# A change to a kernel

A Trainium2 kernel in raw Bass. Each change is traced through the code before it is run; then its result is given, and at the end why.

## The inputs

From the reference program:

~~~python
D_MODEL = 1024
BATCH = 1
SEQ = 256
DEPTH = 2
HEAD_DIM = 64
NSA_Q_HEADS = 6
NSA_KV_HEADS = 2
NSA_HPG = NSA_Q_HEADS // NSA_KV_HEADS
NSA_WIDTH = NSA_Q_HEADS * HEAD_DIM
N_BRANCH = 3
NSA_KV_COLS = N_BRANCH * 2 * NSA_KV_HEADS * HEAD_DIM
CMP_BLOCK = 32
CMP_STRIDE = 16
CMP_HIDDEN = 64
SEL_BLOCK = 64
SEL_TOP_N = 16
WINDOW = 512
FORCE_SCORE = 1.0e4
GLA_HEADS = 6
GLA_DK = 32
GLA_DV = 64
GLA_WIDTH = GLA_HEADS * GLA_DV
GLA_GATE_RANK = 16
GLA_GATE_NORM = 16.0
GLA_CHUNK = 64
POOL_WINDOWS = (2, 4, 8, 16)
POOL_GROUPS = 4
POOL_GROUP = 64
POOL_WIDTH = POOL_GROUPS * POOL_GROUP
MIX_WIDTH = NSA_WIDTH + GLA_WIDTH + POOL_WIDTH
SPLIT_SIZES = (NSA_WIDTH, NSA_KV_COLS, NSA_Q_HEADS * N_BRANCH,
               GLA_HEADS * GLA_DK, GLA_HEADS * GLA_DK, GLA_WIDTH, GLA_GATE_RANK, GLA_WIDTH,
               POOL_WIDTH)
P_IN = sum(SPLIT_SIZES)
D_FF = 4 * D_MODEL
ROPE_THETA = 500000.0
ROPE_DIM = HEAD_DIM // 4
Q_BLOCK = 128
SEL_Q_BLOCK = 32
LN_EPS = 1e-5
CONV_A = 4
def setup_inputs(seed=0):
    out = dict(first_inputs(seed))
    for name, value in second_inputs(seed + 1).items():
        if name != "x":
            out[name + "_2"] = value
    return out
def setup_inputs(seed=0):
    import zlib
    import numpy as np
    out = dict(_drawn_inputs(seed))
    spreads = {}
    factors = {'gla_b_gate': 8.0,
     'gla_norm_g': 8.0,
     'pool_scale': 8.0,
     'l0_lru_b_a_2': 39.829,
     'l0_lru_b_x_2': 8.0,
     'l0_ffn_conv_b_2': 5.399,
     'l1_ssm_conv_b_2': 7.753,
     'l1_ffn_conv_b_2': 8.0,
     'cmp_pos': 4.088}
    for name, (base, spread) in spreads.items():
        noise = np.random.default_rng([zlib.crc32(name.encode()), seed]).standard_normal(out[name].shape)
        drawn = base * np.exp(spread * noise) if base else spread * noise
        out[name] = __import__('jax').numpy.asarray(drawn.astype(out[name].dtype))
    for name, factor in factors.items():
        out[name] = (out[name] * factor).astype(out[name].dtype)
    return out
~~~

## The kernel

This version passes the check below. Parts that the changes do not touch are left out, as marked.

~~~python
from contextlib import ExitStack
import numpy as np
import concourse.bass as bass
from concourse import mybir
P = 128
F32 = mybir.dt.float32
F16 = mybir.dt.float16
BF16 = mybir.dt.bfloat16
ALU = mybir.AluOpType
ACT = mybir.ActivationFunctionType
AX_X = mybir.AxisListType.X
D = 1024
KT = D // P
S = 256
DEPTH = 2
META = 16
T = S + META
HD = 64
NSA_J = 3
CMP_N, CMP_BLOCK, CMP_STRIDE = 15, 32, 16
# ... lines 21 to 41 left out
W_SCALE = 256.0
# ... lines 43 to 127 left out
def plan_stream():
# ... lines 129 to 136 left out
    for kind, name, *rest in stream_items():
# ... lines 138 to 141 left out
        while i < len(widths):
            pair = [i]
# ... lines 144 to 214 left out
def constants():
# ... lines 216 to 242 left out
    last = CMP_STRIDE * np.arange(CMP_N) + CMP_BLOCK - 1
# ... lines 244 to 270 left out
    put("eps", np.tile([LN_EPS, RMS_EPS], (P, 1)))
    return c
def two_stacks(nc, stream, small, params, consts, x_t, meta_t, out_t):
# ... lines 274 to 284 left out
    with ExitStack() as ctx:
# ... lines 286 to 295 left out
        h_all = sb("h", KT * T).rearrange("p (k t) -> p k t", t=T)
        u_all = sb("u", KT * T).rearrange("p (k t) -> p k t", t=T)
        m_all = sb("m", KT * T).rearrange("p (k t) -> p k t", t=T)
        sq_all = sb("sq", KT * T).rearrange("p (k t) -> p k t", t=T)
        rstd = sb("rstd", T)
        lnv = sb("lnv", 48)
        root = sb("root", T)
        power = sb("power", T)
        ARENA = 21700
        arena = sb("arena", ARENA)
        psum = ctx.enter_context(nc.psum_tensor("psum", [P, 8, 512], F32))
        def bank(b, lo=0, hi=512, rows=slice(0, P)):
            return psum[rows, b, lo:hi]
# ... lines 309 to 323 left out
        def pcol(name, i, rows=slice(0, P)):
            return par[rows, PAR[name] + i:PAR[name] + i + 1]
        ident = C("ident", 0, P)
        tri16 = C("tri16", 0, P // 2).bitcast(BF16)
        h1 = h_all[:, :, META:T]
        eps_ln, eps_rms = C("eps", 0, 1), C("eps", 1, 2)
        def over(ap, n):
            return ap.unsqueeze(1).to_broadcast([ap.shape[0], n] + list(ap.shape[1:]))
# ... lines 332 to 416 left out
        sq_ready, sums_done = sem("sq_ready"), sem("sums_done")
        mean_done, shift_done, shifted, ln_acc = sem("mean_done"), sem("shift_done"), sem("shifted"), sem("ln_acc")
        ln_scaled = sem("ln_scaled")
        weighted, post_acc, weighted_sums = sem("weighted"), sem("post_acc"), sem("weighted_sums")
        mean_ready, centred, ln_var, power_ready, root_ready = sem("mean_ready"), sem("centred"), sem("ln_var"), sem("power_ready"), sem("root_ready")
        u_ready, h2_ready, h3_ready, first_out = sem("u_ready"), sem("h2_ready"), sem("h3_ready"), sem("first_out")
# ... lines 423 to 453 left out
        class Tell:
            def __init__(self, eng, chain):
                self.eng, self.chain, self.counts, self.last = eng, chain, {}, None
            def __call__(self, ins, sem=None, value=None, n=1):
                sem = self.chain if sem is None else sem
                ins.then_inc(sem, n)
                self.counts[sem.name] = self.counts.get(sem.name, 0) + n
                self.last = (sem, self.counts[sem.name] if value is None else value)
            def settle(self):
                self.eng.wait_ge(*self.last)
# ... lines 464 to 489 left out
        def _(sp):
# ... lines 491 to 494 left out
            sp.dma_start(h1, x_t).then_inc(x_in, 16)
            load(0)
            load(1)
            sp.dma_start(h_all[:, :, 0:META], meta_t).then_inc(tables_in, 16)
# ... lines 499 to 505 left out
            for k in range(0, KT, 2):
                sp.wait_ge(h2_ready, KT // 2 * 3 + k + 2)
                sp.dma_start(out_t[:, k:k + 2, :], h1[:, k:k + 2, :]).then_inc(out_stored, 16)
            sp.wait_ge(out_stored, 16 * (KT // 2))
        @block.tensor
        def _(pe):
# ... lines 512 to 522 left out
            def tile(name, step, k, j, rhs, n):
                prod = products[name]
                slot, pair, k0, _ = step
# ... lines 526 to 549 left out
            def product(name, rhs, ready, n, after=None, late=None, order=None, pairs=2, begun=0):
# ... lines 551 to 561 left out
                for step in steps[ahead:]:
                    i, pair, k0, ks = step
# ... lines 564 to 579 left out
            def mean_of(b, x, n, start, stop):
                return pe.matmul(bank(b, 0, n), C("mean", 0, P), x, start=start, stop=stop)
            def layer_norm(name, m):
                first = products[name]["first"]
                def shift(j):
                    if j == (2 if m % 2 == 0 else 1):
                        pe.wait_ge(*evac_value(first))
                        mean_of(5, m_all[:, 0, 0:S], S, True, True).then_inc(shift_done, 1)
                def sums(t):
                    pe.wait_ge(*evac_value(first + t))
                    mean_of(5, m_all[:, t, 0:S], S, False, False)
                    pe.wait_ge(sq_ready, squares_of(m) + t + 1)
                    mean_of(4, sq_all[:, t, 0:S], S, False, False)
                def late():
                    pe.wait_ge(ln_acc, m + 1)
                    mean_of(5, root[:, 0:S], S, True, False)
                    mean_of(4, sq_all[:, 0, 0:S], S, True, False)
                    for t in range(added_up(m), KT - 2):
                        sums(t)
                def finish():
                    for t in (KT - 2, KT - 1):
                        pe.wait_ge(*evac_value(first + t))
                        mm = mean_of(5, m_all[:, t, 0:S], S, False, t == KT - 1)
                    mm.then_inc(mean_done, 1)
                    for t in (KT - 2, KT - 1):
                        pe.wait_ge(sq_ready, squares_of(m) + t + 1)
                        mm = mean_of(4, sq_all[:, t, 0:S], S, False, t == KT - 1)
                    mm.then_inc(sums_done, 1)
                return shift, late, finish
            def first_layer(l):
# ... lines 610 to 861 left out
                shift, late, finish = layer_norm(f"out1_{l}", 2 * l)
                product(f"out1_{l}", lambda k: (g_hi[:, k, :], g_lo[:, k, :]), lambda k: pe.wait_ge(x_ready, 8 * (3 * l + 1) + OUT1_ORDER.index(k) + 1), S, shift, late, OUT1_ORDER, pairs=1)
                finish()
                product(f"up1_{l}", x_at, operand_ready(3 * l + 2), S)
                shift, late, finish = layer_norm(f"down1_{l}", 2 * l + 1)
                product(f"down1_{l}", lambda k: (f1_hi[:, k, :], f1_lo[:, k, :]), lambda k: pe.wait_ge(f_ready, FT1 * l + k + 1), S, shift, late)
                finish()
            def pre_norm():
# ... lines 870 to 876 stand in the diff
                pe.wait_ge(post_acc, gathered_of(n) + KT - 3)
                mean_of(4, sq_all[:, 0, tokens], count(tokens), True, False)
                if n < 7:
                    mean_of(5, u_all[:, 0, tokens], count(tokens), True, False)
                    mean_of(6, u_all[:, 2, tokens], count(tokens), True, False)
            def post_norm(name, n):
                first, tokens = products[name]["first"], tokens_of(n)
                for t in (KT - 2, KT - 1):
                    last = t == KT - 1
                    pe.wait_ge(sq_ready, squares_of(4 + n) + t + 1)
                    mm = mean_of(4, sq_all[:, t, tokens], count(tokens), False, last)
                    if last:
                        mm.then_inc(sums_done, 1)
                    if n < 7:
                        pe.wait_ge(post_acc, gathered_of(n) + t)
                        mean_of(5, u_all[:, 1 if last else 5, tokens], count(tokens), False, last)
                        pe.wait_ge(*evac_value(first + t))
                        mm = mean_of(6, u_all[:, t - 3, tokens], count(tokens), False, last)
                        if last:
# ... lines 896 to 1048 left out
            def first_chunk():
# ... lines 1050 to 1053 left out
                pe.matmul(bank(2), C("mean", 0, P, slice(0, 32)), cs_diag, start=True, stop=True).then_inc(cs_spread, SSM_G)
# ... lines 1055 to 1063 left out
            def mamba():
# ... lines 1065 to 1130 left out
                for g in range(SSM_G):
                    pe.wait_ge(zy_sq, g + 1)
                    for i in range(2):
                        mm = pe.matmul(bank(g, 0, count(late)), C("mean", 0, P), (u_all if g < 4 else m_all)[:, 2 * (g % 4) + i, late], start=(i == 0), stop=(i == 1))
# ... lines 1135 to 1138 left out
            for l in range(DEPTH):
                first_layer(l)
            pre_norm()
# ... lines 1142 to 1150 left out
        def _(act):
# ... lines 1152 to 1154 left out
            def evacuate(dst, g, n, func=ACT.Copy, rows=slice(0, P), scale=1.0):
                done(g)
                tell(act.activation(dst, bank(BANK[g], 0, n, rows), func, scale=scale / W_SCALE), *evac_value(g))
            def high_part(i, half=None):
                if i >= len(slots):
                    return
                w, at, off = slots[i]["width"], (i % SPLIT) * SLOT, (i % RAW) * SLOT
                if half is not None:
                    w //= 2
                    at, off = at + half * w, off + half * w
                freed_by_pe(act, i - SPLIT)
                if i >= SPLIT:
                    act.wait_ge(split_ready, i - SPLIT + 1)
                act.wait_ge(slot_full[i % RAW], 16 * (i // RAW + 1))
                tell(act.activation(high[:, at:at + w], raw[:, off:off + w], ACT.Copy, scale=W_SCALE), high_ready if half != 0 else None)
            def product(name, evac, hold=False):
                for n, (i, tiles) in enumerate(ready_steps(name)):
                    for t in tiles:
                        evac(t)
                    if n == 1 and not name.startswith("out1"):
                        high_part(i - 1 + SPLIT)
                    if (n or name.startswith("out1")) and not (hold and i == products[name]["steps"][-1][0]):
                        high_part(i + SPLIT)
                return i + SPLIT
            def single_tile(name, j, dst, n):
                evacuate(dst, products[name]["first"] + j, n)
                if j:
                    high_part(products[name]["steps"][(j - 1) // 2][0] + SPLIT, (j - 1) % 2)
            def high_x(src, dst=x_hi, wait=None, tiles=range(KT)):
                for k in tiles:
# ... lines 1185 to 1194 stand in the diff
                def squares(lo, hi):
                    act.wait_ge(*evac_value(first + hi - 1))
                    tell(act.activation(sq_all[:, lo:hi, 0:S], m_all[:, lo:hi, 0:S], ACT.Square), sq_ready, n=hi - lo)
                def behind(t):
                    if t == 3:
                        act.wait_ge(shifted, m + 1)
                        squares(0, 4)
                    if t == 5:
                        squares(4, 6)
                held = product(name, behind, hold=True)
# ... lines 1205 to 1218 stand in the diff
                def evac(t):
                    j = IN1_NTH[t]
                    rows = slice(0, widths[j])
                    if T_OG <= t < T_OG + 3:
                        done(first + j)
                        tell(act.activation(og_tanh[:, t - T_OG, :], bank(BANK[first + j], 0, S), ACT.Tanh, scale=0.5 / W_SCALE), og_ready)
                        evacuate(p1[:, t, :], first + j, S)
                    elif T_Q <= t < T_Q + NSA_J:
                        evacuate(p1[:, t, :], first + j, S, scale=float(HD) ** -0.5)
# ... lines 1228 to 1232 left out
                def give(n):
                    high_part(steps[n][0] + SPLIT)
                def compression(which):
                    high_part(matrices[f"cmp_{l}_{which}"] + SPLIT)
                base = 6 * l
                def exps(p):
# ... lines 1239 to 1242 left out
                    for g in range(2):
                        for b in range(2):
                            n = 2 * g + b
                            ins = act.activation(e_pair[q][:, g, b, 0:nk], bank(6 + g, b * nk, b * nk + nk), ACT.Exp,
                                                 bias=nm[:, q, n:n + 1], accum_out=nm[:, q, 4 + n:5 + n])
# ... lines 1248 to 1272 left out
                tell(act.activation(gk_l, gk_l, ACT.Exp, scale=-1.0))
                evac(T_GV)
                tell.settle()
                tell(act.activation(gk_l, gk_l, ACT.Ln, bias=1.0), gk_logged)
                act.wait_ge(gates_turned, l + 1)
                tell(act.activation(gates_t, shaped(bank(3, 0, 36), 2, 18), ACT.Exp, scale=-1.0), gates_exped)
# ... lines 1279 to 1283 left out
                act.activation(ep, bc, ACT.Exp, scale=1.0 / 16.0)
                act.activation(en, bc, ACT.Exp, scale=-1.0 / 16.0)
                tell(act.activation(gk_x, gk_l, ACT.Exp, scale=1.0 / 16.0), decays_ready)
# ... lines 1287 to 1306 left out
                tell(act.activation(o_sq, gmix[:, 3:6, :], ACT.Square), o_squared)
# ... lines 1308 to 1310 left out
                act.activation(o_rs[:, 0:2, :], shaped(bank(4), 2, S), ACT.Ln, bias=eps_rms)
                tell(act.activation(o_rs[:, 2, :], bank(5, 0, S), ACT.Ln, bias=eps_rms))
                tell.settle()
                tell(act.activation(o_rs, o_rs, ACT.Exp, scale=-0.5), o_rstd)
# ... lines 1315 to 1327 left out
                tell(act.activation(hid_tanh[:, :, 0:CMP_N], hid_tanh[:, :, 0:CMP_N], ACT.Tanh, scale=GELU_ROOT), hid_ready)
# ... lines 1329 to 1333 left out
                for g in range(2):
                    r = slice(g * HD, g * HD + HD)
                    act.activation(kc[r, 0:CMP_N], bank(4 + g, 0, CMP_N, r), ACT.Copy, scale=0.5)
                    ins = act.activation(vc[0:CMP_N, g, :], bank(4 + g, 64, 64 + HD, slice(0, CMP_N)), ACT.Copy, scale=0.5)
# ... lines 1338 to 1343 left out
                tell(act.activation(sc[:, :, 0:CMP_N], sc[:, :, 0:CMP_N], ACT.Exp), cmp_exped)
# ... lines 1345 to 1355 left out
                for g in range(4):
                    r = slice(64 * (g % 2), 64 * (g % 2) + 64)
                    tell(act.activation(gmix[r, 6 + g // 2, :], bank(6, (g // 2) * S, (g // 2) * S + S, r), ACT.Identity,
                                        scale=pcol(f"pool_scale{l}", g // 2, r)), pool_mixed)
# ... lines 1360 to 1363 left out
                high_x(gmix, g_hi, lambda k: act.wait_ge(gla_mixed, 3 * l + k - 2), (5,))
                copy_out(5)
                high_x(gmix, g_hi, lambda k: act.wait_ge(nsa_ready, 3 * l + k + 1), range(3))
                layer_norm(f"out1_{l}", 2 * l, 1, l)
                up = products[f"up1_{l}"]["first"]
                def relu(t):
                    if t >= 4:
# ... lines 1371 to 1387 stand in the diff
                act.preload_act_table_set("natural_log_exp_and_others")
                def evac(t):
                    g = first + t
                    done(g)
                    tell(act.activation(sq_all[:, t, tokens], bank(BANK[g], 0, wide), ACT.Square, scale=1.0 / W_SCALE), sq_ready)
                    ins = act.activation(m_all[:, t, tokens], bank(BANK[g], 0, wide), ACT.Identity, scale=pcol(weight, t))
                    if n == 7:
# ... lines 1395 to 1399 left out
                    tell(act.activation(u_all[:, 2 + t if t < 6 else t - 3, tokens], bank(BANK[g], 0, wide), ACT.Square, scale=pcol(weight, t)), *evac_value(g))
                held = product(name, evac, hold=True)
                act.wait_ge(sums_done, 2 * DEPTH + 1 + (n + 1) // 2)
                inverse_root(rstd[:, tokens], bank(4, 0, wide), eps_rms)
                high_part(held)
                if n < 7:
                    act.wait_ge(power_ready, 1 + (n + 1) // 2)
                    inverse_root(root[:, tokens], power[:, tokens], eps_rms)
            def second_ffn(l):
# ... lines 1409 to 1413 left out
                def last_tap(t):
# ... lines 1415 to 1419 left out
                    tell(act.activation(buf[:, i % GATED, 0:outputs], bank(BANK[g], ahead, ahead + outputs), ACT.Identity, scale=pcol(f"ffn_w{l}", 2 * 2 * FT2 + t),
                                        bias=pcol(f"ffn_b{l}", t)), conv_acc)
# ... lines 1422 to 1426 left out
            def griffin():
                first, steps = products["in_g"]["first"], products["in_g"]["steps"]
                def give(n):
                    high_part(steps[n][0] + SPLIT)
                def give_lru(half):
                    high_part(matrices[f"lru_{half}"] + SPLIT)
                def conv(i):
                    g = first + XR[i]
                    done(g)
                    tell(act.activation(xr[:, i, :], bank(BANK[g], 0, T), ACT.Identity, scale=pcol("lru_w", 24 + i), bias=pcol("lru_b", i)), conv_acc)
                def query(i):
                    g = first + GQ[i]
                    done(g)
                    act.activation(kv_t[:, 2, META * i:META * i + META], bank(BANK[g], 2 * P, T), ACT.Copy, scale=float(HD) ** -0.5 / W_SCALE)
                    evacuate(qt[:, i, :], g, T, scale=float(HD) ** -0.5)
                def gate(i):
                    evacuate(gg[:, i, :], first + GG[i], T)
                def recurrence_gates(lo, hi):
                    for nth in range(lo, hi):
                        n = LRU_ORDER[nth]
                        act.wait_ge(lru_done, nth + 1)
                        dst = (rg if n < 8 else ig)[:, n % 8, :]
                        tell(act.activation(dst, bank(LRU_BANKS[nth], 0, T), ACT.Tanh, bias=pcol("lru_ba" if n < 8 else "lru_bx", n % 8),
                                            scale=0.5 / W_SCALE), lru_gated)
                def decays(half):
                    i = slice(4 * half, 4 * half + 4)
                    act.wait_ge(lru_log, half + 1)
                    act.activation(a_sc[:, i, 1:T], la[:, i, 1:T], ACT.Exp)
                    act.activation(th[:, i, :], la[:, i, :], ACT.Tanh, scale=-1.0)
                    tell(act.activation(sq_all[:, i, :], la[:, i, :], ACT.Exp, scale=2.0), lru_exp)
# ... lines 1457 to 1474 left out
                def mixed_high(u):
                    act.wait_ge(sw_pv, u + 1)
                    dst, src = swa_mixed(yb_hi, u)
# ... lines 1478 to 1565 left out
            def mamba():
# ... lines 1567 to 1579 left out
                def evac(t):
# ... lines 1581 to 1583 left out
                    if i == 8:
                        act.wait_ge(cs_ready, 1)
                        tell(act.activation(dts[0:32, 4, :], dts[0:32, 4, :], ACT.Exp, scale=-1.0), ssd_end)
                    done(g)
                    tell(act.activation(xbc[:, i, :], bank(BANK[g], 0, T), ACT.Identity, scale=pcol("ssm_w", 96 + i), bias=pcol("ssm_b", i)), conv_acc)
# ... lines 1589 to 1595 left out
                act.activation(dtt[0:META, 0], shaped(bank(7, 0, 96, slice(0, META)), 3, 32), ACT.Copy)
                tell(act.activation(dtt[:, 1:3], shaped(bank(7, 96, 288), 2, 3, 32), ACT.Copy), dtt_ready)
                for ci, (t0, n) in enumerate(CHUNKS):
# ... lines 1599 to 1606 left out
                    if ci == 0:
                        act.wait_ge(seg_ready, SSM_G)
                        tell(act.activation(seg_all[0:n], seg_all[0:n], ACT.Exp), ssd_exp, n=SSM_G)
                        continue
                    for g in range(SSM_G):
                        q = 8 * ci + g
                        if ci:
# ... lines 1614 to 1617 left out
                            act.activation(e2[:, q % 2], shaped(bank(2 + q % 2), 4, P), ACT.Exp)
                        act.wait_ge(seg_ready, q + 1)
                        s = seg[0:n, q % 2, :, 0:n]
                        tell(act.activation(s, s, ACT.Exp), ssd_exp)
# ... lines 1622 to 1624 left out
                high_part(products["in_z"]["steps"][-1][0] + SPLIT, 1)
# ... lines 1626 to 1628 left out
                for g in range(SSM_G):
                    act.wait_ge(zy_ready, g + 1)
                    dst = (u_all if g < 4 else m_all)[:, 2 * (g % 4):2 * (g % 4) + 2, late]
                    tell(act.activation(dst, xbc[:, 2 * g:2 * g + 2, late], ACT.Square), zy_sq)
# ... lines 1633 to 1635 left out
                for g in range(SSM_G):
                    act.wait_ge(zy_sums, g + 1)
                    tell(act.activation(g_rs[:, g, late], bank(g, 0, count(late)), ACT.Ln, bias=eps_rms, scale=float(D) / 256.0))
                tell.settle()
                for g in (0, SSM_G // 2):
                    part = g_rs[:, g:g + SSM_G // 2, late]
                    tell(act.activation(part, part, ACT.Exp, scale=-0.5), zy_rstd, n=SSM_G // 2)
                for g in range(SSM_G):
                    high_y(g)
                out_product("out_m", 5, "mix_post1")
            act.wait_ge(x_in, 16)
            high_x(h1)
            for i in range(SPLIT):
                high_part(i)
# ... lines 1650 to 1657 stand in the diff
            pre_norm(4)
            mamba()
            pre_norm(6)
            second_ffn(1)
        @block.vector
        def _(dve):
            tell = Tell(dve, dve_chain)
            def low_part(i, half=None):
                if i >= len(slots):
                    return
                w, at, off = slots[i]["width"], (i % SPLIT) * SLOT, (i % RAW) * SLOT
                if half is not None:
                    w //= 2
                    at, off = at + half * w, off + half * w
                dve.wait_ge(high_ready, i + 1)
                tell(dve.scalar_tensor_tensor(low[:, at:at + w], raw[:, off:off + w], W_SCALE, high[:, at:at + w], ALU.mult,
                                              ALU.subtract), split_ready if half != 0 else None)
            def product(name, evac=lambda t: None, hold=False):
                for n, (i, tiles) in enumerate(ready_steps(name)):
                    for t in tiles:
                        evac(t)
                    if n == 1 and not name.startswith("out1"):
                        low_part(i - 1 + SPLIT)
                    if (n or name.startswith("out1")) and not (hold and i == products[name]["steps"][-1][0]):
                        low_part(i + SPLIT)
                return i + SPLIT
            def behind_tile(name, j):
                if j > 0:
                    low_part(products[name]["steps"][(j - 1) // 2][0] + SPLIT, (j - 1) % 2)
            def low_x(src, p, tiles=range(KT)):
                hi, lo = (g_hi, g_lo) if src is gmix else (x_hi, x_lo)
                for k in tiles:
                    dve.wait_ge(xh_ready, 8 * p + (OUT1_ORDER.index(k) if src is gmix else k) + 1)
                    n = src.shape[2]
                    tell(dve.tensor_tensor(lo[:, k, 0:n], src[:, k, :], hi[:, k, 0:n], ALU.subtract), x_ready)
            def residual(name, m):
                first = products[name]["first"]
                def add(t):
                    g = first + t
                    if t == 2:
                        dve.wait_ge(shift_done, m + 1)
                        tell.settle()
                        tell(dve.scalar_tensor_tensor(m_all[:, :, 0:S], over(bank(5, 0, S), KT), -float(KT), m_all[:, :, 0:S], ALU.mult, ALU.add),
                             shifted)
                        tell.settle()
                    dve.wait_ge(tile_done, g + 1)
                    dve.wait_ge(m_scaled, m + 1)
                    tell(dve.scalar_tensor_tensor(m_all[:, t, 0:S], bank(BANK[g], 0, S), 1.0 / W_SCALE, m_all[:, t, 0:S], ALU.mult, ALU.add),
                         *evac_value(g))
                return product(name, add, hold=True)
            def layer_norm(m, which, l, held):
                dve.wait_ge(mean_done, m + 1)
                tell.settle()
# ... lines 1711 to 1724 stand in the diff
                    tell(dve.scalar_tensor_tensor(x_lo[:, k, 0:S], m_all[:, k, 0:S], pcol(f"ln{which}_b{l}", k), x_hi[:, k, 0:S],
                                                  ALU.add, ALU.subtract), x_ready)
                last = m == 2 * DEPTH - 1
# ... lines 1728 to 1739 stand in the diff
                def evac_wait(t):
                    dve.wait_ge(*evac_value(first + IN1_NTH[t]))
                def give(n):
                    low_part(steps[n][0] + SPLIT)
                def rotate(i):
                    pair = roped[:, 2 * i:2 * i + 2, :]
                    dve.wait_ge(rope_done, 3 * l + i + 1)
                    tell(dve.tensor_tensor(pair, shaped(bank(3), 2, S), over(C("sin", 0, S), 2), ALU.mult))
                    tell.settle()
                    dve.wait_ge(cos_ready, 3 * l + i + 1)
                    tell(dve.tensor_tensor(pair, pair, rope_cos[:, 2 * i:2 * i + 2, :], ALU.add), roped_ready)
                base = 6 * l
                def maxima(p):
                    nk, q = (p // NSA_J + 1) * P, p % 2
                    pair = psum[:, 6:8, 0:2 * nk].rearrange("p g (b n) -> p g b n", b=2)
                    dve.wait_ge(scores_done, base + p + 1)
                    own = pair[:, :, :, nk - P:nk]
                    tell(dve.tensor_tensor(own, own, over(over(tri16, 2), 2), ALU.add))
                    tell.settle()
                    tell(dve.tensor_reduce(shaped(nm[:, q, 0:4], 2, 2), pair, AX_X, ALU.max, negate=True), scores_max)
# ... lines 1760 to 1776 left out
                for i in range(2):
                    ins = dve.tensor_scalar(shaped(gk_x, 2, S)[:, i, :], bank(7, i * S, i * S + S), pcol(f"b_gate{l}", i), None, ALU.add)
# ... lines 1779 to 1782 left out
                tell(dve.scalar_tensor_tensor(gk_l, gk_x, 0.0, gk_l, ALU.min, ALU.subtract))
# ... lines 1784 to 1787 left out
                tell(dve.tensor_tensor(shaped(gk_l, 8, GLA_C), chunked[:, :, GLA_C - 1:GLA_C].to_broadcast([P, 8, GLA_C]), chunked, ALU.subtract), bcum_ready)
# ... lines 1789 to 1805 left out
                for which, src in ((0, roped[:, T_KC, :]), (1, p1[:, T_VC, :])):
                    windows = bass.AP(src.tensor, src.offset, [list(src.ap[0]), [1, CMP_BLOCK], [CMP_STRIDE, CMP_N]])
                    pos = par[:, PAR[f"pos{l}"] + 32 * which:PAR[f"pos{l}"] + 32 * which + 32]
                    tell(dve.tensor_tensor(tb[:, which], windows, along(pos, CMP_N), ALU.add), tb_ready)
# ... lines 1810 to 1835 left out
                for q in range(4):
                    dst, src = gla_out(gmix[:, 3:6, :], q)
# ... lines 1838 to 1872 left out
                low_part(matrices[f"cmp_{l}_1"] + SPLIT)
# ... lines 1874 to 1887 left out
                tell(dve.tensor_tensor(s15, s15, along(sc_s[:, 1, :], CMP_N), ALU.subtract), cmp_shifted)
# ... lines 1889 to 1917 left out
                for j in range(NSA_J):
                    compressed_mixed(j)
                low_x(gmix, 3 * l + 1, range(3))
                give(10)
                layer_norm(2 * l, 1, l, residual(f"out1_{l}", 2 * l))
                up = products[f"up1_{l}"]["first"]
                def square(t):
# ... lines 1925 to 1948 stand in the diff
                    alone = t >= KT - 2
                    if n < 7:
                        dve.wait_ge(weighted, weighted_of(n) + t + 1)
                        hm = u_all[:, 0 if t == 0 else 5 if t == KT - 2 else 1, tokens]
                        tell(dve.tensor_tensor(hm, h_all[:, t, tokens], m_all[:, t, tokens], ALU.mult), post_acc if alone else None)
                    if t == 0 or alone:
                        return
                    tell.settle()
                    dve.wait_ge(*evac_value(first + t))
                    if n < 7:
                        tell(dve.tensor_tensor(u_all[:, 0, tokens], u_all[:, 0, tokens], u_all[:, 1, tokens], ALU.add))
                        tell(dve.tensor_tensor(u_all[:, 2, tokens], u_all[:, 2, tokens], u_all[:, 2 + t, tokens], ALU.add))
                    tell(dve.tensor_tensor(sq_all[:, 0, tokens], sq_all[:, 0, tokens], sq_all[:, t, tokens], ALU.add), post_acc)
                    tell.settle()
                return product(name, gather, hold=True)
            def post_norm(n, name=None, held=None):
                tokens = tokens_of(n)
                wide, r, x = count(tokens), rstd[:, tokens], root[:, tokens]
                dve.wait_ge(root_ready, 2 * DEPTH + 1 + n)
                tell.settle()
                if n < 7:
# ... lines 1970 to 1976 left out
                    tell(dve.tensor_tensor(power[:, tokens], power[:, tokens], x, ALU.add))
                    tell.settle()
                    tell(dve.tensor_scalar(power[:, tokens], power[:, tokens], 0.0, None, ALU.max), power_ready)
                own = KT // 2 if n < 7 else KT
                for k in range(0, own, 2):
                    pair = m_all[:, k:k + 2, tokens]
                    tell(dve.tensor_tensor(pair, pair, over(r, 2), ALU.mult))
                    tell.settle()
                    tell(dve.tensor_tensor(h_all[:, k:k + 2, tokens], h_all[:, k:k + 2, tokens], pair, ALU.add), h2_ready, n=2)
                    if n < 7 and k == 0:
                        tell.settle()
                        dve.wait_ge(root_ready, 2 * DEPTH + 2 + n)
# ... lines 1989 to 2000 left out
                low_part(held)
            def taps(dst, g, taps_in_all, acc_value, weight, tokens, outputs):
                dve.wait_ge(conv_acc, acc_value)
                for back in range(1, taps_in_all):
                    lo = max(0, back - (tokens - outputs))
                    n, at = outputs - lo, tokens - outputs - back + lo
                    ins = dve.scalar_tensor_tensor(dst[:, lo:outputs], bank(BANK[g], at, at + n), weight(taps_in_all - 1 - back), dst[:, lo:outputs],
# ... lines 2008 to 2029 left out
            def griffin():
# ... lines 2031 to 2050 left out
                def biased(u):
# ... lines 2052 to 2065 left out
                    if c == 2:
                        sink, minus = par[:, PAR["sinks_last"]:PAR["sinks_last"] + 2], lnv[:, 0:2]
                        largest, left = st[:, 0, 0:2], st[:, 3, 0:2]
                        bias = st[:, 1, 0:2]
                    else:
                        sink = shaped(par[:, PAR["sinks"]:PAR["sinks"] + 16], 2, SWA_J)[:, :, j0:j0 + n]
                        minus = shaped(lnv[:, 32:48], 2, SWA_J)[:, :, j0:j0 + n]
                        largest, bias, left = (shaped(st[:, i, 0:2 * n], 2, n) for i in (0, 1, 3))
# ... lines 2074 to 2082 left out
                def mixed_low(u):
                    dve.wait_ge(yb_high, u + 1)
                    dst, src = swa_mixed(yb_lo, u)
# ... lines 2086 to 2181 left out
            def mamba():
# ... lines 2183 to 2212 left out
                for ci, (t0, n) in enumerate(CHUNKS):
                    rows = slice(0, n)
                    for i in range(4):
                        dve.wait_ge(x_turned, 4 * ci + i + 1)
                        src = shaped(bank(4 + i, rows=rows), 8, HD)
                        ins = dve.tensor_tensor(shaped(xdt[rows, 512 * i:512 * i + 512], 8, HD), src, along(dtt[rows, ci, 0, 8 * i:8 * i + 8], HD), ALU.mult)
                        if ci < 2:
                            ins = dve.tensor_tensor(shaped(xw[rows, 512 * i:512 * i + 512], 8, HD), src, along(dtt[rows, ci, 2, 8 * i:8 * i + 8], HD), ALU.mult)
                    tell(ins, xdt_ready)
                    if ci == 0:
                        first_chunk()
                        continue
                    def segments(g):
# ... lines 2226 to 2229 left out
                        for h in range(4):
                            ins = dve.scalar_tensor_tensor(seg[rows, q % 2, h, 0:n], bank(2 + q % 2, h * n, h * n + n, rows),
                                                           dtt[rows, ci, 1, 4 * g + h:4 * g + h + 1], C("ssd_causal", 0, n, rows), ALU.subtract, ALU.min)
                        tell(ins, seg_ready)
                    def scores(g):
# ... lines 2235 to 2237 left out
                        tell(dve.tensor_tensor(s, s, over(bank(4 + q % 2, 256, 256 + n, rows), 4), ALU.mult), mt_ready)
                    def outputs(g):
# ... lines 2240 to 2246 left out
                        for i in range(2):
                            t = xbc[:, 2 * g + i, t0:t0 + n]
                            ins = dve.scalar_tensor_tensor(t, t, pcol("d_skip", 2 * g + i), bank(4 + q % 2, i * n, i * n + n), ALU.mult, ALU.add)
# ... lines 2250 to 2267 left out
                def low_y(g):
                    dve.wait_ge(ym_high, g + 1)
                    for i in (2 * g, 2 * g + 1):
                        tell(dve.tensor_tensor(ym_lo[:, i, late], xbc[:, i, late], ym_hi[:, i, late], ALU.subtract), y_ready)
                for g in range(SSM_G):
                    dve.wait_ge(zy_rstd, g + 1)
                    dve.wait_ge(zy_sq, g + 1)
                    for i in range(2):
                        t = xbc[:, 2 * g + i, late]
                        tell(dve.scalar_tensor_tensor(t, t, pcol("gate_norm", 2 * g + i), g_rs[:, g, late], ALU.mult, ALU.mult), zy_normed)
# ... lines 2278 to 2281 left out
            low_x(h1, 0)
            for i in range(SPLIT):
                low_part(i)
            dve.wait_ge(tables_in, 64)
            for name, n in (("ffn_w0", 3 * 2 * FT2), ("ffn_w1", 3 * 2 * FT2), ("lru_w", 32), ("ssm_w", 4 * 32),
                            ("mix_post0", KT), ("ffn_post0", KT), ("mix_post1", KT), ("ffn_post1", KT)):
                at = par[:, PAR[name]:PAR[name] + n]
                ins = dve.tensor_scalar(at, at, 1.0 / W_SCALE, None, ALU.mult)
# ... lines 2290 to 2297 stand in the diff
            post_norm(3, "mix_pre1", held)
            held = mamba()
            post_norm(5, "ffn_pre1", held)
            second_ffn(1)
            post_norm(7)
        @block.gpsimd
        def _(pool):
            tell = Tell(pool, pool_chain)
            pool.wait_ge(tables_in, 64)
            pool.wait_ge(x_in, 16)
# ... lines 2308 to 2320 stand in the diff
                    tell(pool.tensor_scalar(m_all[:, :, 0:S], h1, ALPHA, None, ALU.mult), m_scaled)
            def gather(name, m):
                first, total = products[name]["first"], root[:, 0:S]
                pool.wait_ge(shifted, m + 1)
                tiles = added_up(m)
                for t in range(1, tiles):
                    pool.wait_ge(*evac_value(first + t))
                    tell(pool.tensor_tensor(total, m_all[:, 0, 0:S] if t == 1 else total, m_all[:, t, 0:S], ALU.add))
                    tell.settle()
                    if t >= 3:
                        pool.wait_ge(sq_ready, squares_of(m) + (4 if t == 3 else 6))
                        for i in ((1, 2, 3) if t == 3 else (t,)):
                            tell(pool.tensor_tensor(sq_all[:, 0, 0:S], sq_all[:, 0, 0:S], sq_all[:, i, 0:S], ALU.add),
                                 ln_acc if i == tiles - 1 else None)
                            tell.settle()
            def hidden_low(n0, tiles, a, b, depth, hi, lo, tmp, n):
                for t in range(tiles):
# ... lines 2338 to 2340 left out
                    tell(pool.tensor_tensor(lo[:, t, 0:n], tmp[:, t % 2, 0:n], hi[:, t, 0:n], ALU.subtract), f_ready)
            def add_residual(n):
                pool.wait_ge(root_ready, 2 * DEPTH + 1 + n)
                pool.wait_ge(post_acc, gathered_of(n) + KT - 1)
                tokens = tokens_of(n)
                for k in range(KT // 2, KT):
                    tell(pool.tensor_tensor(m_all[:, k, tokens], m_all[:, k, tokens], rstd[:, tokens], ALU.mult))
                    tell.settle()
                    tell(pool.tensor_tensor(h_all[:, k, tokens], h_all[:, k, tokens], m_all[:, k, tokens], ALU.add), h3_ready)
            for l in range(DEPTH):
# ... lines 2351 to 2359 left out
                for i in range(3):
                    evac_wait((T_KS, T_Q, T_Q + 2)[i])
                    tell(pool.tensor_tensor(rope_cos[:, 2 * i:2 * i + 2, :], p1[:, 2 * i:2 * i + 2, :], over(C("cos", 0, S), 2), ALU.mult), cos_ready)
# ... lines 2363 to 2365 left out
                for step, dst in enumerate((pool_a, pool_b, pool_a, pool_b)):
                    tell(pool.tensor_tensor(dst[:, :, 16:272], live[:, :, 16:272], live[:, :, 16 - shift:272 - shift], ALU.add))
# ... lines 2368 to 2370 left out
                    tell(pool.tensor_tensor(pool_d[r, i, :], dst[r, i, 16:272], inv[r, i, :], ALU.mult))
                    tell.settle()
                    live, shift = dst, 2 * shift
                tell(pool.tensor_tensor(pool_d, pool_d, pool_u[:, :, 16:272], ALU.subtract), pooled)
                pool.wait_ge(pool_done, l + 1)
                tell.settle()
                tell(pool.tensor_scalar(m_all[:, :, 0:S], h1, ALPHA, None, ALU.mult), m_scaled)
                gather(f"out1_{l}", 2 * l)
                layer_norm(2 * l, 1, l)
                hidden_low(FT1 * l, FT1, f_relu, f_relu, 4, f1_hi, f1_lo, f_sq, S)
                gather(f"down1_{l}", 2 * l + 1)
                layer_norm(2 * l + 1, 2, l)
# ... lines 2383 to 2434 left out
        for i, pair, k0, ks in prod["steps"]:
# ... lines 2436 to 2447 left out
        for which in range(2):
# ... lines 2449 to 2525 left out
~~~

## The check

Each version is built for the chip and then run in the instruction-level simulator with its race detector on. The run must end, and the outputs must be finite and agree with the reference within bounds. A version can fail by a data race, a semaphore race, a deadlock, NaN or inf, wrong values, a read of memory that it has not written, or a refusal by the build. The simulator fills memory that was never written with NaN and refuses most reads of bytes that still belong to an earlier tile.

## Change 1, to the kernel above

~~~diff
--- before.py
+++ after.py
@@ -870,7 +870,7 @@
                 norm = 2 * DEPTH
                 for k in range(KT):
                     pe.wait_ge(sq_ready, squares_of(norm) + k + 1)
-                    mm = mean_of(4, sq_all[:, k, :], T, k == 0, k == KT - 1)
+                    mm = mean_of(6, sq_all[:, k, :], T, k == 0, k == KT - 1)
                 mm.then_inc(sums_done, 1)
             def gathered(n):
                 tokens = tokens_of(n)
@@ -1185,10 +1185,11 @@
                     if wait:
                         wait(k)
                     tell(act.activation(dst[:, k, 0:src.shape[2]], src[:, k, :], ACT.Copy), xh_ready)
-            def inverse_root(dst, src, eps):
-                tell(act.activation(dst, src, ACT.Ln, bias=eps))
-                tell.settle()
-                tell(act.activation(dst, dst, ACT.Exp, scale=-0.5), root_ready)
+            def inverse_root(dst, src, eps, log=None):
+                log = dst if log is None else log
+                tell(act.activation(log, src, ACT.Ln, bias=eps))
+                tell.settle()
+                tell(act.activation(dst, log, ACT.Exp, scale=-0.5), root_ready)
             def layer_norm(name, m, which, l):
                 first = products[name]["first"]
                 act.preload_act_table_set("natural_log_exp_and_others")
@@ -1205,14 +1206,18 @@
                 squares(KT - 2, KT - 1)
                 squares(KT - 1, KT)
                 act.wait_ge(ln_var, m + 1)
-                inverse_root(rstd[:, 0:S], rstd[:, 0:S], eps_ln)
+                inverse_root(bank(4, 0, S), rstd[:, 0:S], eps_ln, rstd[:, 0:S])
+                if m == 2 * DEPTH - 1:
+                    tell(act.activation(sq_all[:, :, 0:META], h_all[:, :, 0:META], ACT.Square))
+                    for k in range(KT):
+                        act.wait_ge(ln_scaled, 8 * m + k + 1)
+                        tell(act.activation(sq_all[:, k, META:T], m_all[:, k, 0:S], ACT.Square, bias=pcol(f"ln{which}_b{l}", k)), sq_ready)
+                    return held
                 for k in range(KT):
                     act.wait_ge(ln_scaled, 8 * m + k + 1)
-                    if m == 2 * DEPTH - 1:
-                        tell(act.activation(h1[:, k, :], m_all[:, k, 0:S], ACT.Identity, bias=pcol(f"ln{which}_b{l}", k)), first_out)
-                        continue
                     tell(act.activation(x_hi[:, k, 0:S], m_all[:, k, 0:S], ACT.Identity, bias=pcol(f"ln{which}_b{l}", k)), xh_ready)
                 high_part(held)
+                return held
             def first_layer(l):
                 first = products[f"in1_{l}"]["first"]
                 widths, steps = products[f"in1_{l}"]["widths"], products[f"in1_{l}"]["steps"]
@@ -1371,17 +1376,16 @@
                         act.wait_ge(f_ready, FT1 * l + t - 3)
                     evacuate(f_relu[:, t % 4, :], up + t, S, ACT.Relu)
                 product(f"up1_{l}", relu)
-                layer_norm(f"down1_{l}", 2 * l + 1, 2, l)
-            def pre_norm(n):
-                for k in range(0, KT if n == 0 else 0, 2):
-                    act.wait_ge(first_out, k + 2)
-                    tell(act.activation(sq_all[:, k:k + 2, :], h_all[:, k:k + 2, :], ACT.Square), sq_ready, n=2)
+                return layer_norm(f"down1_{l}", 2 * l + 1, 2, l)
+            def pre_norm(n, held=None):
                 if n == 0:
-                    act.wait_ge(power_ready, 1)
-                    inverse_root(root, power, eps_rms)
+                    act.wait_ge(sums_done, 2 * DEPTH + 1)
+                    inverse_root(bank(5, 0, T), bank(6, 0, T), eps_rms, root)
                 for k in range(KT):
                     act.wait_ge(u_ready, 8 * (n // 2) + k + 1)
                     tell(act.activation(x_hi[:, k, tokens_of(n)], sq_all[:, k, tokens_of(n)], ACT.Copy), xh_ready)
+                if held is not None:
+                    high_part(held)
             def out_product(name, n, weight):
                 first, tokens = products[name]["first"], tokens_of(n)
                 wide = count(tokens)
@@ -1650,8 +1654,8 @@
             act.wait_ge(tables_in, 64)
             act.wait_ge(params_scaled, 1)
             for l in range(DEPTH):
-                first_layer(l)
-            pre_norm(0)
+                held = first_layer(l)
+            pre_norm(0, held)
             griffin()
             pre_norm(2)
             second_ffn(0)
@@ -1711,14 +1715,15 @@
                 mean = root[:, 0:S]
                 tell(dve.tensor_copy(mean, bank(5, 0, S)), mean_ready)
                 tell.settle()
-                tell(dve.tensor_tensor(rstd[:, 0:S], mean, mean, ALU.mult))
+                tell(dve.tensor_tensor(rstd[:, 0:S], mean, bank(5, 0, S), ALU.mult))
                 tell.settle()
                 dve.wait_ge(sums_done, m + 1)
                 tell(dve.tensor_tensor(rstd[:, 0:S], bank(4, 0, S), rstd[:, 0:S], ALU.subtract))
                 tell.settle()
                 tell(dve.tensor_scalar(rstd[:, 0:S], rstd[:, 0:S], 0.0, None, ALU.max), ln_var)
-                pair = m_all[:, 0:2, 0:S]
-                tell(dve.tensor_tensor(pair, pair, over(mean, 2), ALU.subtract))
+                for k in range(0, KT // 2, 2):
+                    pair = m_all[:, k:k + 2, 0:S]
+                    tell(dve.tensor_tensor(pair, pair, over(bank(5, 0, S), 2), ALU.subtract))
                 tell.settle()
                 def low(k):
                     dve.wait_ge(xh_ready, 8 * (2, 3, 5)[m] + k + 1)
@@ -1728,12 +1733,14 @@
                 dve.wait_ge(root_ready, m + 1)
                 for k in range(KT + 1):
                     if k < KT:
-                        if k >= 2:
-                            dve.wait_ge(centred, (KT - 2) * m + k - 1)
-                        tell(dve.scalar_tensor_tensor(m_all[:, k, 0:S], m_all[:, k, 0:S], pcol(f"ln{which}_g{l}", k), rstd[:, 0:S],
+                        if k >= KT // 2:
+                            dve.wait_ge(centred, KT // 2 * (m - 1) + k + 1)
+                        tell(dve.scalar_tensor_tensor(m_all[:, k, 0:S], m_all[:, k, 0:S], pcol(f"ln{which}_g{l}", k), bank(4, 0, S),
                                                       ALU.mult, ALU.mult), ln_scaled)
                     if k and not last:
                         low(k - 1)
+                if last:
+                    return held
                 low_part(held)
             def first_layer(l):
                 first, steps = products[f"in1_{l}"]["first"], products[f"in1_{l}"]["steps"]
@@ -1925,24 +1932,25 @@
                     dve.wait_ge(*evac_value(up + t))
                     tell(dve.tensor_tensor(f1_hi[:, t, :], f_relu[:, t % 4, :], f_relu[:, t % 4, :], ALU.mult), fh_ready)
                 product(f"up1_{l}", square)
-                layer_norm(2 * l + 1, 2, l, residual(f"down1_{l}", 2 * l + 1))
+                return layer_norm(2 * l + 1, 2, l, residual(f"down1_{l}", 2 * l + 1))
             def normalised(n, name, k):
                 tokens = tokens_of(n)
-                tell(dve.scalar_tensor_tensor(sq_all[:, k, tokens], h_all[:, k, tokens], pcol(name, k), root[:, tokens], ALU.mult, ALU.mult), u_ready)
+                tell(dve.scalar_tensor_tensor(sq_all[:, k, tokens], h_all[:, k, tokens], pcol(name, k), root[:, tokens] if n else bank(5, 0, T), ALU.mult, ALU.mult), u_ready)
             def low_u(n, k):
                 dve.wait_ge(xh_ready, 8 * (6 + n // 2) + k + 1)
                 tokens = tokens_of(n)
                 tell(dve.tensor_tensor(x_lo[:, k, tokens], sq_all[:, k, tokens], x_hi[:, k, tokens], ALU.subtract), x_ready)
-            def pre_norm(name):
-                dve.wait_ge(sums_done, 2 * DEPTH + 1)
-                tell(dve.tensor_copy(power, bank(4, 0, T)), power_ready)
-                tell.settle()
+            def pre_norm(name, held):
                 dve.wait_ge(root_ready, 2 * DEPTH + 1)
                 for k in range(KT + 2):
                     if k < KT:
+                        dve.wait_ge(first_out, k + 1)
                         normalised(0, name, k)
+                    if k == 1:
+                        tell(dve.tensor_copy(power, bank(6, 0, T)), power_ready)
                     if k >= 2:
                         low_u(0, k - 2)
+                low_part(held)
             def out_product(name, n):
                 first, tokens = products[name]["first"], tokens_of(n)
                 def gather(t):
@@ -2290,8 +2298,8 @@
             at = par[:, PAR["lru_ba"]:PAR["lru_ba"] + 16]
             tell(dve.tensor_scalar(at, at, 0.5, None, ALU.mult), params_scaled)
             for l in range(DEPTH):
-                first_layer(l)
-            pre_norm("mix_pre0")
+                held = first_layer(l)
+            pre_norm("mix_pre0", held)
             held = griffin()
             post_norm(1, "ffn_pre0", held)
             held = second_ffn(0)
@@ -2308,13 +2316,12 @@
             def layer_norm(m, which, l):
                 pool.wait_ge(mean_ready, m + 1)
                 pool.wait_ge(sums_done, m + 1)
-                for k in range(2, KT):
+                for k in range(KT // 2, KT):
                     tell(pool.tensor_tensor(m_all[:, k, 0:S], m_all[:, k, 0:S], root[:, 0:S], ALU.subtract), centred)
-                if m == 2 * DEPTH - 1:
-                    return
                 for k in range(KT):
                     pool.wait_ge(ln_scaled, 8 * m + k + 1)
-                    tell(pool.tensor_scalar(h1[:, k, :], m_all[:, k, 0:S], pcol(f"ln{which}_b{l}", k), None, ALU.add))
+                    tell(pool.tensor_scalar(h1[:, k, :], m_all[:, k, 0:S], pcol(f"ln{which}_b{l}", k), None, ALU.add),
+                         first_out if m == 2 * DEPTH - 1 else None)
                 if which == 1:
                     pool.wait_ge(x_ready, 8 * (3 * l + 3))
                     tell.settle()
~~~

### Trace

1. Hunks in diff order.
- PE `pre_norm`: the sum of squares moves from bank 4 to bank 6, 272 columns.
- ACT `inverse_root`: optional `log` buffer, so Ln and Exp may have different destinations.
- ACT `layer_norm`: 1/sigma goes to bank 4, with the log in `rstd`. For m = 3 it squares straight into `sq_all` and returns `held` without `high_part`; the ACT writes of `h1` and `first_out` go.
- ACT `first_layer`/`pre_norm`: waits on `first_out` and `power_ready` are replaced by `sums_done` 5. Ln reads bank 6 into `root`, Exp writes bank 5, and `high_part(held)` comes last.
- DVE `layer_norm`: mean square reads bank 5; tiles 0..3 are centred from bank 5; the `centred` value changes; the scale reads bank 4; the last norm defers `low_part`.
- DVE `normalised`/`pre_norm`: factor from bank 5 for n = 0, `first_out` waits, `power` copied from bank 6 at k = 1, `low_part(held)` last.
- Pool `layer_norm`: centres tiles 4..7; for m = 3 it now writes `h1` and increments `first_out`.

2. Are the new operands legal? `tensor_tensor(rstd, mean, bank(5))` has SBUF `root` and one PSUM input. `tensor_tensor(pair, pair, over(bank(5), 2))` has one PSUM input, and so has the `scalar_tensor_tensor` with `bank(4)`. The Trainium skill's PSUM page allows one PSUM tensor input per VectorE instruction and 4-byte writes from ScalarE. All are F32, and `bank(5, 0, T)` is 272 × 4 = 1088 bytes, inside 2 KiB. The Pool operands are `m_all`, `root`, `h1` and `pcol`, all SBUF. Legal.

3. `centred` counts. Pool now gives 4 per norm, so after norm m the total is 4(m + 1). DVE waits `KT // 2 * (m - 1) + k + 1` for k ≥ 4. m = 0: k = 4 waits 1, k = 7 waits 4. m = 3: k = 4 waits 13, which is 12 + 1; k = 7 waits 16. Each names its own tile. Tiles 0..3 are centred by DVE at k = 0 and k = 2, both on the chain, followed by `tell.settle()`. All eight tiles are centred once.

4. May DVE overwrite tiles 2 and 3 of `m_all` early? Their readers are Pool `gather` and ACT `squares`. DVE has passed `mean_done` m + 1 and `sums_done` m + 1. PE reached `sums_done` after every `sq_ready` wait and after `ln_acc`, which Pool raises after its adds. Ordered on both.

5. Bank 4 inside one norm. PE's last write gives `sums_done`; DVE reads the bank into `rstd`, settles, and then gives `ln_var`. ACT waits `ln_var`, does Ln in `rstd`, settles, and Exp writes bank 4 with `root_ready`. DVE waits `root_ready` m + 1 before scaling. Meanwhile DVE reads bank 5, a different bank. No collision between ACT and DVE here.

6. Does the next product reach bank 4 while DVE still reads it? `low(0)` is issued after the scale of k = 1, so `x_ready` can admit tile 0 of `up1` while scales 2..7 still read bank 4. A product writing bank 4 in its opening steps would collide. The table `BANK` and the body of `product` are left out. The printed lines do show the norm sums in banks 4 and 5 beside live output tiles, which keeps those tiles elsewhere. For `up1` and `in1` the opening banks cannot be read. Later tiles that need every k are safe, since `x_ready` for k = 7 follows scale 7. This remains an open condition.

7. Last norm, m = 3, ACT. The meta square writes `sq_all[:, :, 0:META]`, reading meta columns of `h_all`, loaded under the `tables_in` 64 wait. Old readers of `sq_all` ended before `ln_var`, through `sums_done`. Then k = 0 waits `ln_scaled` 25, k = 7 waits 32, each adding 1 to `sq_ready`: eight in all, as the four doubles gave. PE's `squares_of(norm) + k + 1` therefore still matches. The meta write precedes them on ACT, whose queue the skill calls strict FIFO; is completion covered too? The first square carries a chain increment and PE waits only for the later `sq_ready`. The printed kernel relies on the same form: `ep` and `en` carry no semaphore of their own, and `gk_x` raises `decays_ready` after them. A later completion in the same pipeline is what covers the earlier one.

8. Is the value the same? ACT computes Square(m_all + bias), the square of the value Pool puts into `h1`, and the meta part is squared from `h_all`. Both the 16 meta and 256 token columns exist before PE reads them.

9. Pool, m = 3. It waits `ln_scaled` 25..32, writes `h1[:, k, :]`, and gives `first_out` 1..8. The ACT increments of `first_out` are gone, so one engine feeds it. ACT touches only columns 0..15 of `h_all` at that time, Pool 16..271: disjoint. DVE waits `first_out` k + 1 before `normalised(0, name, k)`, so the read of `h_all` is covered. The `which == 1` block is skipped. Nothing before DVE's scale waits on `first_out`, so there is no cycle.

10. Bank 6. PE starts it after `sq_ready`, hence after DVE's scale of tile 0 and after all `down1_1` tiles were evacuated through `mean_done`. DVE may be reading bank 4 for k = 1..7, which explains the new bank. ACT waits `sums_done` 5, the next value after 4 norms, and reads bank 6 into `root`. Pool's reads of `root` for centring ended before `centred` 16, DVE's `ln_scaled` 32, and ACT's last square. The write of `root` is ordered.

11. Bank 5. DVE's centring reads precede `ln_scaled`, so ACT's Exp write is behind them. `root_ready` becomes 2·DEPTH + 1 = 5 and DVE waits 5. After that ACT only copies `sq_all` to `x_hi`, touching no bank. DVE's overwrite of `sq_all[:, k]` follows PE's sums through `sums_done` and `root_ready`.

12. DVE's copy of bank 6 into `power` at k = 1 precedes `low_u(0, 0)` at k = 2, which gives the first `x_ready`. An `in_g` matmul gated on it cannot meet bank 6 under that read. `power_ready` is still 1; ACT's later wait for n = 1 is 1 + 1 = 2, and needs the post-norm increment. The removed wait on 1 was needed only for reading `power`, now replaced by bank 6 under `sums_done`.

13. Bank 5 against `in_g`. `normalised(0, name, k)` for k = 3..7 reads bank 5 after the first `x_ready`. An opening tile of `in_g` in bank 5 would race. `in_g` is gated on all eight k for any later tile; its opening banks lie in the omitted table. Open, like step 6.

14. Deferred `high_part(held)`/`low_part(held)`. ACT needs the last `down1_1` step freed and split; both are past. ACT's copies need `u_ready`, which DVE gives without `high_ready`; DVE's `low_u` needs `xh_ready`, which ACT gives first. Both then do part `held` before Griffin's parts, so `high_ready` order stays i-monotone. The PE pre-norm uses no weight slot. For l = 0, DVE returns None and only the l = 1 value is used. No cycle.

15. Weighing: counts, orderings, values and operands all close on printed lines. The riskiest new accesses are the long DVE reads of banks 4 and 5 while PE opens the next product. For later tiles the `x_ready` wait closes them; for the opening tiles the bank table decides and is not printed. No printed line shows a collision, and moving the sum to bank 6 fits a plan that accounts for such reads. The forecast is a pass, with a PSUM race as the remaining risk.

Verdict before the run: it passes the check (chance of passing: 75 in 100).

### Result

The version passed the check. It also gave the right result on a Trainium2 chip.

## Why change 1 passed

A near version failed with a data race:

~~~text
PsumBankConflict: PSUM bank conflict (core 0): PE WRITE(psum) and the earlier DVE READ(psum) both use PSUM bank 4, partitions 0-31, and nothing orders them: the earlier instruction is DVE instruction #498 and engine PE is only synchronized with DVE instructions through #493.
[cut]
~~~

From that version to this one:

~~~diff
--- before.py
+++ after.py
@@ -871,5 +871,5 @@
                 for k in range(KT):
                     pe.wait_ge(sq_ready, squares_of(norm) + k + 1)
-                    mm = mean_of(4, sq_all[:, k, :], T, k == 0, k == KT - 1)
+                    mm = mean_of(6, sq_all[:, k, :], T, k == 0, k == KT - 1)
                 mm.then_inc(sums_done, 1)
             def gathered(n):
@@ -1381,5 +1381,5 @@
                 if n == 0:
                     act.wait_ge(sums_done, 2 * DEPTH + 1)
-                    inverse_root(bank(5, 0, T), bank(4, 0, T), eps_rms, root)
+                    inverse_root(bank(5, 0, T), bank(6, 0, T), eps_rms, root)
                 for k in range(KT):
                     act.wait_ge(u_ready, 8 * (n // 2) + k + 1)
@@ -1948,5 +1948,5 @@
                         normalised(0, name, k)
                     if k == 1:
-                        tell(dve.tensor_copy(power, bank(4, 0, T)), power_ready)
+                        tell(dve.tensor_copy(power, bank(6, 0, T)), power_ready)
                     if k >= 2:
                         low_u(0, k - 2)
~~~

The tightest place is the last layer norm, where PE starts the pre-norm sums before DVE has finished scaling. ACT raises `sq_ready` for tile 0 once `ln_scaled` reaches 25. PE then runs its first `mean_of`, while DVE's scalings of tiles 1 to 7 may still read 1/sigma from `bank(4, 0, S)`. PE's wait on `sq_ready` covers only the scalings up to the tile being summed.

The line that keeps this right is `mm = mean_of(6, sq_all[:, k, :], T, k == 0, k == KT - 1)`: PE writes a bank that DVE is not reading. ACT's Ln and DVE's copy into `power` follow it to bank 6. ACT waits `sums_done` 5, DVE waits `root_ready` 5, and the copy stands before the first `low_u`, hence before the first `x_ready` that can admit the next product.

The near version summed in bank 4. Its message names a PE write and the earlier DVE instruction #498 in bank 4, with PE ordered only through #493. The DVE read is likely one of the later scalings. The message states the rule: unordered accesses by two engines to one bank and the same partitions conflict. The Trainium skill's PSUM page calls such a collision a hardware error. The near version on a chip: not run.

The trace in hindsight. The forecast was right. Step 10 decided it: PE may begin after the scaling of tile 0 while DVE reads bank 4 for k = 1..7, "which explains the new bank". The near run supports that. The recount agrees: `centred` waits 1 to 4 at m = 0 and 13 to 16 at m = 3, `ln_scaled` 25 to 32, `sums_done` 5.

Steps 6 and 13 left the opening banks of `up1` and `in_g` open because `BANK` and the body of `product` are left out. The clean run settles both for the simulator. Step 13's gating of later tiles on all eight k rests on unseen lines too. Step 15 ranked these doubts above the pre-norm sum, the place the near version shows to be the tight one.

To carry over. When a per-token factor moves into a PSUM bank that DVE reads tile by tile, check every PE write released by a per-tile semaphore: where the increment for tile k follows the read of tile k and no later one, the wait for tile k orders only the reads up to tile k, so the write needs another bank or a wait for the last read.
